# A change to a kernel

A Trainium2 kernel in raw Bass for eight cores. Each change is traced through the code before it is run; then its result is given, and at the end why.

## The inputs

From the reference program:

~~~python
D_MODEL = 1024
BATCH = 16
SEQ = 2048
DEPTH = 2
D_MIX = D_MODEL
HEAD_DIM = 64
ATTN_WIDTH = D_MIX // 2
N_ATTN_HEADS = ATTN_WIDTH // HEAD_DIM
GCONV_WIDTH = D_MIX // 4
CCONV_WIDTH = D_MIX - ATTN_WIDTH - GCONV_WIDTH
DILATED_PAIRS = ((128, 1), (512, 4), (2048, 16))
ATTN_BLOCK = 128
GCONV_K = 3
CCONV_K = 31
D_FF = 11 * D_MODEL // 4
IN_SPLITS = (ATTN_WIDTH, ATTN_WIDTH, ATTN_WIDTH,
             GCONV_WIDTH, GCONV_WIDTH, GCONV_WIDTH,
             CCONV_WIDTH, CCONV_WIDTH)
D_IN = sum(IN_SPLITS)
RMS_EPS = 1e-6
LN_EPS = 1e-5
kernel_name = "hybrid_dilated_attn_gconv_conformer_macaron"
def setup_inputs(seed: int = 0) -> dict:
    key = jax.random.key(seed)
    ks = jax.random.split(key, 20)
    f32 = jnp.float32
    def nrm(k, shape, fan_in):
        return jax.random.normal(k, shape, f32) * (fan_in ** -0.5)
    def gain(k, shape):
        return 1.0 + 0.01 * jax.random.normal(k, shape, f32)
    return {
        "x": jax.random.normal(ks[0], (BATCH, SEQ, D_MODEL), f32),
        "w_in": nrm(ks[1], (DEPTH, D_MODEL, D_IN), D_MODEL),
        "w_out": nrm(ks[2], (DEPTH, D_MIX, D_MODEL), D_MIX),
        "gconv_w": nrm(ks[3], (DEPTH, GCONV_K, GCONV_WIDTH), GCONV_K),
        "cconv_w": nrm(ks[4], (DEPTH, CCONV_K, CCONV_WIDTH), CCONV_K),
        "cconv_b": 0.01 * jax.random.normal(ks[5], (DEPTH, CCONV_WIDTH), f32),
        "cln_g": gain(ks[6], (DEPTH, CCONV_WIDTH)),
        "cln_b": 0.01 * jax.random.normal(ks[7], (DEPTH, CCONV_WIDTH), f32),
        "ffn1_wg": nrm(ks[8], (DEPTH, D_MODEL, D_FF), D_MODEL),
        "ffn1_wu": nrm(ks[9], (DEPTH, D_MODEL, D_FF), D_MODEL),
        "ffn1_wd": nrm(ks[10], (DEPTH, D_FF, D_MODEL), D_FF),
        "ffn2_wg": nrm(ks[11], (DEPTH, D_MODEL, D_FF), D_MODEL),
        "ffn2_wu": nrm(ks[12], (DEPTH, D_MODEL, D_FF), D_MODEL),
        "ffn2_wd": nrm(ks[13], (DEPTH, D_FF, D_MODEL), D_FF),
        "norm_ffn1": gain(ks[14], (DEPTH, D_MODEL)),
        "norm_mix": gain(ks[15], (DEPTH, D_MODEL)),
        "norm_ffn2": gain(ks[16], (DEPTH, D_MODEL)),
        "norm_final": gain(ks[17], (D_MODEL,)),
    }
~~~

## The kernel

This version passes the check below. Parts that the changes do not touch are left out, as marked.

~~~python
import contextlib
import numpy as np
import concourse.bass as bass
import concourse.mybir as mybir
from concourse.bass_utils import run_bass_kernel_spmd
F32 = mybir.dt.float32
BF16 = mybir.dt.bfloat16
ALU = mybir.AluOpType
AF = mybir.ActivationFunctionType
D = 1024
S = 2048
DFF = 2816
DIN = 2816
NCH = 8
NFC = 22
NT = 4
TS = 512
N_CORES = 8
SEQ_PER_CORE = 2
PL = 100
# ... lines 21 to 26 left out
class Prog:
# ... lines 28 to 33 left out
    def op(self, eng, fn, reads=(), writes=(), dma_key=None, nd=1):
        o = _Op()
        o.idx = len(self.ops)
        o.eng = eng
        o.fn = fn
        o.is_dma = dma_key is not None
        o.key = dma_key
        o.signal = False
        o.sigidx = 0
        o.count = 0
        deps = set()
        for s in reads:
            w = self.last_writer.get(s)
            if w is not None:
                deps.add(w)
        for s in writes:
            w = self.last_writer.get(s)
            if w is not None:
                deps.add(w)
            for r in self.readers.get(s, ()):
                deps.add(r)
        for s in reads:
            self.readers.setdefault(s, []).append(o.idx)
        for s in writes:
            self.readers[s] = []
            self.last_writer[s] = o.idx
        deps.discard(o.idx)
        if o.is_dma:
            c = self.dma_counts.get(dma_key, 0) + nd
            self.dma_counts[dma_key] = c
            o.count = c
        o.deps = deps
        self.ops.append(o)
        return o.idx
# ... lines 68 to 75 left out
    def emit(self, nc, final_wait_ops=()):
# ... lines 77 to 87 left out
        with contextlib.ExitStack() as st:
            sems = {e: st.enter_context(nc.semaphore("s_" + e)) for e in COMPUTE}
            dsems = {k: st.enter_context(nc.semaphore("d_" + str(k))) for k in self.dma_counts}
# ... lines 91 to 94 left out
            def run_stream(ename, eobj):
                waited = {}
                for o in streams.get(ename, []):
                    need = {}
                    for d in o.deps:
                        do = ops[d]
                        if do.is_dma:
                            sem, val, k = dsems[do.key], 16 * do.count, ("d", do.key)
                        else:
                            if self._skip(do, ename):
                                continue
                            sem, val, k = sems[do.eng], do.sigidx, ("c", do.eng)
                        if need.get(k, (None, 0))[1] < val:
                            need[k] = (sem, val)
                    for k, (sem, val) in need.items():
                        if waited.get(k, 0) >= val:
                            continue
                        waited[k] = val
                        eobj.wait_ge(sem, val)
                    ins = o.fn(eobj)
# ... lines 115 to 117 left out
                    elif o.signal:
                        ins.then_inc(sems[o.eng], 1)
# ... lines 120 to 124 left out
            def _(e):
                run_stream("sp", e)
            @block.tensor
            def _(e):
                run_stream("pe", e)
            @block.scalar
            def _(e):
                run_stream("act", e)
            @block.vector
            def _(e):
                run_stream("dve", e)
            @block.gpsimd
            def _(e):
                run_stream("pool", e)
def build_program(nseq, layers):
# ... lines 140 to 155 left out
    K = 1024
    ABYTES = 172 * K
    H_o, R_o, Y_o, SB0 = 64 * K, 96 * K, 96 * K, 128 * K
    with contextlib.ExitStack() as st:
        sb = lambda n, s, d: st.enter_context(nc.sbuf_tensor(n, s, d))
# ... lines 161 to 163 left out
        PAR = sb("PAR", [128, NPAR], F32)
        BIASB = sb("BIASB", [128, 12, 256], BF16)
        HALO = sb("HALO", [128, 4], BF16)
        IDF = sb("IDF", [128, 160], F32)
        IDB = sb("IDB", [128, 128], BF16)
        ONEB = sb("ONEB", [128, 128], BF16)
        ONEF = sb("ONEF", [128, 128], F32)
# ... lines 171 to 176 stand in the diff
        def rb(off, n):
            return A[:, off // 2: off // 2 + n]
        def rf(off, n):
            return A[:, off // 2: off // 2 + 2 * n].bitcast(F32)
        def ps(b):
            return ["P%d" % b]
        X = rf(0, NT * NCH * TS).rearrange("p (n c t) -> p n c t", n=NT, c=NCH)
        H = rb(H_o, NT * NCH * TS).rearrange("p (n c t) -> p n c t", n=NT, c=NCH)
        def xs(c, tt, n=1):
            return rg((tt * NCH + c) * 2 * K, 2 * K * n)
        def hs_(c, tt, n=1):
            return rg(H_o + (tt * NCH + c) * K, K * n)
        def tsl(tt):
            return slice(tt * TS, (tt + 1) * TS)
# ... lines 191 to 194 left out
        SQS = [rb(SQS_o + i * K, TS) for i in range(2)]
        RSTD = [rf(o, TS) for o in RSTD_o]
        SQF = rf(SQF_o, NCH * TS).rearrange("p (c t) -> p c t", c=NCH)
        def emission(P, plan):
            cnt = {"sg": 0, "zb": 0, "e": 0, "pt": 0, "ev": 0, "fb": 0, "cb": 0}
            def nxt(k, n):
                v = cnt[k] % n
                cnt[k] += 1
                return v
            P.op("sp", lambda e: e.dma_start(out=PAR[:], in_=par_d), writes=["PAR"], dma_key="cPAR")
            P.op("sp", lambda e: e.dma_start(out=IDF[:], in_=ident_d), writes=["IDF"], dma_key="cIDF")
# ... lines 206 to 211 stand in the diff
                i = q
                P.op("sp", lambda e, q=q, i=i: e.dma_start(
                    out=WS[i][:].rearrange("p a b -> p (a b)"), in_=mask_d[:, q * 1024:(q + 1) * 1024]),
                    writes=["WS%d" % i], dma_key="WS%d" % i)
                P.op("pool", lambda e, q=q, i=i: e.tensor_copy(
                    out=BIASB[:, q * 4:(q + 1) * 4, :],
                    in_=WS[i][:].rearrange("p a b -> p (a b)").rearrange("p (t c) -> p t c", t=4)),
                    reads=["WS%d" % i], writes=["BIASB"])
            def wload(n):
                src, nk = plan[n]
                i, j = n % NWS, n % NWB
                P.op("sp", lambda e, i=i, src=src, nk=nk: e.dma_start(out=WS[i][:, 0:nk, :], in_=src),
# ... lines 224 to 236 left out
            bg = []
            def bg_step(n=1):
                for _ in range(n):
                    if bg:
                        bg.pop(0)()
            def bg_drain():
                bg_step(len(bg))
            def norm_tiles(gcol0, tiles, final=None, folds="dve"):
# ... lines 245 to 264 left out
                def scale(tt, c, si):
                    dst = H[:, tt, c, :] if final is None else X[:, tt, c, :]
# ... lines 267 to 280 left out
                nop = lambda: None
                return (a["q"] + a["f"] + b["q"][0:2] + a["t"] + [b["q"][2]] + a["r"] + [b["q"][3], a["s"][0], b["f"][0], a["s"][1], b["f"][1],
                        a["s"][2], b["f"][2], a["s"][3], b["f"][3]] + a["s"][4:] + [nop, nop] + b["t"] + [nop, nop] + b["r"] + b["s"])
            def ffn(l, which, gcol0, after, early):
                Wg, Wu, Wd = wg_d[which][l], wu_d[which][l], wd_d[which][l]
                for half in range(2):
# ... lines 287 to 289 left out
                    for fc in range(NFC):
                        jg = wtile(Wg[fc], 8)
# ... lines 292 to 316 left out
                    for dc in range(NCH):
                        js = [wtile(Wd[dc, :, 0:8, :], 8), wtile(Wd[dc, :, 8:16, :], 8), wtile(Wd[dc, :, 16:22, :], 6)]
                        for tl, tt in enumerate(tiles):
                            by = 4 + nxt("ev", 2)
                            for pc_ in range(3):
                                fcs = list(range(pc_ * 8, min(NFC, pc_ * 8 + 8)))
                                def mmd(e, js=js, by=by, tl=tl, fcs=fcs):
                                    for fc in fcs:
                                        aoff = R_o + (fc * 1024 + tl * TS) * 2
                                        i = e.matmul(PS[by], lhsT=WB[js[fc // 8]][:, fc % 8, :], rhs=rb(aoff, TS),
                                                     start=(fc == 0), stop=(fc == NFC - 1))
                                    return i
                                areads = []
                                for fc in fcs:
                                    areads += rg(R_o + (fc * 1024 + tl * TS) * 2, TS * 2)
                                P.op("pe", mmd, reads=["WB%d" % js[pc_]] + areads, writes=ps(by))
                            P.op("dve", lambda e, by=by, dc=dc, tt=tt: e.scalar_tensor_tensor(
                                out=X[:, tt, dc, :], in0=PS[by], scalar=0.5, in1=X[:, tt, dc, :],
# ... lines 335 to 341 stand in the diff
                    for c in range(NCH):
                        i = e.matmul(PS[b], lhsT=WB[j][:, c, :], rhs=H[:, tt, c, :], start=(c == 0), stop=(c == NCH - 1))
                    return i
                P.op("pe", mm, reads=["WB%d" % j] + hs_(0, tt, NCH), writes=ps(b))
            def yoff(yc, tt):
                return Y_o + (yc * S + tt * TS) * 2
            CT_o = 96 * K
            GDG_o = 100 * K
# ... lines 350 to 358 stand in the diff
            def gconv_setup(l, j, ct_o=CT_o, gdg_o=GDG_o, gx_o=GT_o, gb_o=GB_o):
                pc = l * PL + 24 + j * 3
                DG = rb(gdg_o, 3 * 128).rearrange("p (k m) -> p k m", k=3)
                P.op("pool", lambda e: e.memset(HALO[:, 2 * j:2 * j + 2], 0.0), writes=["HALO%d" % j])
                P.op("dve", lambda e: e.tensor_tensor(
                    out=DG, in0=IDF[:, 0:128].unsqueeze(1).to_broadcast([128, 3, 128]),
                    in1=PAR[:, pc:pc + 3].unsqueeze(2).to_broadcast([128, 3, 128]), op=ALU.mult),
                    reads=["IDF", "PAR"], writes=rg(gdg_o, 768))
                def x(tt, jw, b):
                    go = gx_o[tt % len(gx_o)]
                    zproj(jw, tt, b)
                    P.op("act", lambda e: e.copy(out=rf(go, TS), in_=PS[b]), reads=ps(b), writes=rg(go, 2 * K))
# ... lines 371 to 384 left out
                def conv(tt, b):
                    go = gb_o[tt % len(gb_o)]
                    to = ct_o + (tt % 2) * 2 * K
                    T = rb(to, TS + 2)
                    def cv(e):
                        for k in range(3):
                            i = e.matmul(PS[b], lhsT=DG[:, k, :], rhs=T[:, k:k + TS], start=(k == 0), stop=(k == 2))
                        return i
                    P.op("pe", cv, reads=rg(gdg_o, 768) + rg(to, 2 * TS + 4), writes=ps(b))
                    yo = yoff(4 + j, tt)
                    P.op("dve", lambda e: e.tensor_tensor(out=rb(yo, TS), in0=PS[b], in1=rf(go, TS), op=ALU.mult),
                         reads=ps(b) + rg(go, 2 * K), writes=rg(yo, TS * 2))
                return x, c, g, conv
            def cconv_setup(l, j):
# ... lines 399 to 405 stand in the diff
                U = rb(U_o[j], S)
                def gate(tt, jw, b):
                    go = GT_o[tt % 2]
                    zproj(jw, tt, b)
                    P.op("act", lambda e: e.activation(out=rf(go, TS), in_=PS[b], func=AF.Tanh, scale=0.5),
                         reads=ps(b), writes=rg(go, 2 * K))
                def val(tt, jw, b):
                    go = GT_o[tt % 2]
                    zproj(jw, tt, b)
# ... lines 415 to 432 stand in the diff
                            for g in range(4):
                                i = e.matmul(PS[b][32 * g:32 * g + 32, :], lhsT=DG[:, g * 8 + q, :],
# ... lines 435 to 457 stand in the diff
                    P.op("pool", lambda e: e.tensor_tensor(out=RSC[:, tsl(tt)], in0=rf(so[0], TS), in1=rf(so[1], TS), op=ALU.add),
                         reads=rg(so[0], 2 * K) + rg(so[1], 2 * K), writes=rr)
                def stats(tt):
                    mr, rr = rg(MEAN_o + tt * 2 * K, 2 * K), rg(RSC_o + tt * 2 * K, 2 * K)
                    for b, src, sr in ((4, MEAN, mr), (5, RSC, rr)):
                        P.op("pe", lambda e, b=b, src=src: e.matmul(PS[b], lhsT=ONEF[:], rhs=src[:, tsl(tt)], start=True, stop=True),
# ... lines 464 to 470 stand in the diff
                         reads=mr, writes=rg(mo, 2 * K))
                    P.op("dve", lambda e: e.scalar_tensor_tensor(out=RSC[:, tsl(tt)], in0=PS[5], scalar=1.0 / 256, in1=rf(mo, TS),
                                                                 op0=ALU.mult, op1=ALU.subtract),
                         reads=ps(5) + rg(mo, 2 * K), writes=rr)
                def rs():
                    r = rg(RSC_o, 8 * K)
                    P.op("act", lambda e: e.activation(out=RSC, in_=RSC, func=AF.Ln, scale=1.0, bias=EPS[:, 1:2]), reads=r + ["EPS"], writes=r)
                    P.op("act", lambda e: e.activation(out=RSC, in_=RSC, func=AF.Exp, scale=-0.5), reads=r, writes=r)
                def apply(h, j):
                    t = slice(h * 1024, (h + 1) * 1024)
                    no = NRM_o[(2 * h + j) % 2]
                    NR = rf(no, 1024)
                    nr = rg(no, 4 * K)
                    P.op("dve", lambda e: e.tensor_tensor(out=NR, in0=V[j][:, t], in1=MEAN[:, t], op=ALU.subtract),
                         reads=rg(V_o[j] + h * 4 * K, 4 * K) + rg(MEAN_o + h * 4 * K, 4 * K), writes=nr)
                    P.op("dve", lambda e: e.tensor_tensor(out=NR, in0=NR, in1=RSC[:, t], op=ALU.mult),
                         reads=nr + rg(RSC_o + h * 4 * K, 4 * K), writes=nr)
                    yo = yoff(6 + j, 2 * h)
                    P.op("act", lambda e: e.activation(out=rb(yo, 1024), in_=NR, func=AF.Silu, bias=PAR[:, pbb + j:pbb + j + 1],
                                                       scale=PAR[:, pg + j:pg + j + 1]),
# ... lines 491 to 504 stand in the diff
                r, b = i // nb, i % nb
                if dil == 1:
                    return view[:, b * 128:(b + n) * 128]
                return view.rearrange("p (m r) -> p r m", r=dil)[:, r, b * 128:(b + n) * 128]
# ... lines 509 to 514 stand in the diff
                res = []
                state = {}
                def group(which, tt):
# ... lines 518 to 530 stand in the diff
                return res
# ... lines 532 to 538 stand in the diff
                def trs(e):
                    for k in range(8):
                        i = e.transpose(out=psb[:, k * 128:(k + 1) * 128], in_=tokset(VT, o, half * 8 + k), identity=IDB[:])
                    return i
                rd = rg(vo + half * 2 * K, 2 * K) if o == 0 else rg(vo, 4 * K)
                P.op("pe", trs, reads=rd + ["IDB"], writes=ps(b))
                P.op("act", lambda e: e.copy(out=VOB[slot].rearrange("p b (x f) -> p b x f", f=64)[:, :, 0:4:3, :],
                                             in_=psb.rearrange("p (b a f) -> p b a f", a=2, f=64)),
                     reads=ps(b), writes=rg(VO_o + 4 * K * slot, 4 * K))
            def attention(l, projs, fillers, late):
                units = []
                for t in range(4):
                    units.append((2, t, [(4 * t + j, 128) for j in range(4)], True))
                for r in range(4):
                    for p in range(2):
                        units.append((1, r, [(4 * r + 2 * p, 256), (4 * r + 2 * p + 1, 256 if p == 0 else 128)], p == 1))
# ... lines 555 to 601 stand in the diff
                    o, quad, blocks, last = units[u]
                    g0 = 6 * hp + 2 * (2 - o)
# ... lines 604 to 620 stand in the diff
                        for pi in sorted({st_[1] for st_ in steps}):
                            rd += rg(PT_o + 2 * K * pi, 2 * K)
                        for sl in sorted({(g0 + st_[0] // 8) % 4 for st_ in steps}):
                            rd += rg(VO_o + 4 * K * sl, 4 * K)
                        P.op("pe", f, reads=rd, writes=ps(4 + a))
                    if not last:
                        return
                    for a in range(2):
                        src = PS[4 + a]
                        sl = rg(ND_o[a], 8 * K)
                        if o == 2:
                            dst = ND[a].rearrange("p (m r) -> p r m", r=16)[:, 4 * quad:4 * quad + 4, :]
                            src = src.rearrange("p (r m) -> p r m", r=4)
                            P.op("dve", lambda e, dst=dst, src=src: e.tensor_copy(out=dst, in_=src), reads=ps(4 + a), writes=sl)
                            continue
                        if o == 1:
                            dst = ND[a].rearrange("p (m r) -> p r m", r=4)[:, quad, :]
                        else:
                            dst = ND[a][:, tsl(quad)]
# ... lines 640 to 644 left out
                def finish(hp, quad):
                    t = tsl(quad)
                    nr = [rg(ND_o[a] + quad * 2 * K, 2 * K) for a in range(2)]
                    ro = RC_o + (quad % 2) * 2 * K
                    R_, rr = rf(ro, TS), rg(ro, 2 * K)
                    Yv, yw = rb(yoff(hp, quad), TS), rg(yoff(hp, quad), K)
                    def ln(a):
                        dst, src = (R_[0:64, :], ND[0][64:128, t]) if a == 0 else (R_[64:128, :], ND[1][0:64, t])
                        P.op("act", lambda e: e.activation(out=dst, in_=src, func=AF.Ln), reads=nr[a], writes=rr)
                    def ex():
                        P.op("act", lambda e: e.activation(out=R_, in_=R_, func=AF.Exp, scale=-1.0), reads=rr, writes=rr)
                    def mul():
                        for a in range(2):
                            rows = slice(64 * a, 64 * a + 64)
# ... lines 659 to 665 stand in the diff
                scores(1)
                for n in range(80):
                    hp, u = n // 20, n % 20
                    values(n)
                    while u == 19 and fin:
                        fin.pop(0)()
                    if n + 2 < 80:
                        scores(n + 2)
                    if u != 19 and fin:
                        fin.pop(0)()
                    for _ in range(nfill.get(u, 0)):
                        if fillers:
                            fillers.pop(0)()
                    if u in side and hp + side[u][0] < 4:
                        transposes(hp + side[u][0], side[u][1])
                    for fn in late.get(n, ()):
                        fn()
            def mixer(l, after):
                Win = w_in_d[l]
                for tt in (2, 3):
# ... lines 686 to 714 stand in the diff
                    cc[j][0](2, wts[j][0], zb())
                    if j == 0:
                        gconv(0, cb())
                    bg_step(2)
                    cc[j][1](2, wts[j][1], zb())
                    if j == 0:
# ... lines 721 to 761 stand in the diff
                    if k == 0 and tt > 0:
                        st1["f"][3](tt - 1, 6 + nxt("fb", 2))
# ... lines 764 to 773 stand in the diff
                        jw = wtile(Wout[dc], 8)
                        for tt in (2 * half, 2 * half + 1):
                            b = nxt("zb", 4)
                            def mm(e, jw=jw, b=b, tt=tt):
                                for yc in range(NCH):
                                    i = e.matmul(PS[b], lhsT=WB[jw][:, yc, :], rhs=rb(yoff(yc, tt), TS),
# ... lines 780 to 791 left out
                bg_drain()
# ... lines 793 to 800 left out
            def program():
                order = [(s, l, k) for s in range(nseq) for l in layers for k in range(3)]
                goff = (0, 8, 16)
                def tail(s, tiles, nexts):
                    steps = norm_tiles(2 * PL, tiles, final=lambda tt: store_x(s, tt))
# ... lines 806 to 815 left out
                for n, (s, l, k) in enumerate(order):
                    if n + 1 < len(order) and order[n + 1][0] == s:
                        _, l2, k2 = order[n + 1]
# ... lines 819 to 833 left out
        _, plan = emission(Prog(), [])
        P = Prog()
        finals, _ = emission(P, plan)
        P.emit(nc, final_wait_ops=finals)
# ... lines 838 to 863 left out
    for tid in range(12):
# ... lines 865 to 878 left out
def kernel(**inputs):
    x = np.asarray(inputs["x"], np.float32)
    nb = x.shape[0]
# ... lines 882 to 892 left out
~~~

## The check

Each version is built for the chip and then run in the instruction-level simulator with its race detector on. The run must end, and the outputs must be finite and agree with the reference within bounds. A version can fail by a data race, a semaphore race, a deadlock, NaN or inf, wrong values, a read of memory that it has not written, or a refusal by the build. The simulator fills memory that was never written with NaN and refuses most reads of bytes that still belong to an earlier tile.

## Change 1, to the kernel above

~~~diff
--- before.py
+++ after.py
@@ -171,6 +171,7 @@
         EPS = sb("EPS", [128, 2], F32)
         PSUM = st.enter_context(nc.psum_tensor("psum", [128, 8, TS], F32))
         PS = [PSUM[:, i, :] for i in range(8)]
+        us_d = [nc.dram_tensor("ushift%d" % j, [128, 2080], BF16, kind="Internal").ap() for j in range(2)]
         xsp_d = nc.dram_tensor("xspill", [2, 128, NCH, TS], F32, kind="Internal").ap()
         def rg(off, nbytes):
             return ["R%d" % g for g in range(off // 1024, (off + nbytes - 1) // 1024 + 1)]
@@ -206,6 +207,10 @@
             P.op("pool", lambda e: e.tensor_copy(out=IDB[:], in_=IDF[:, 0:128]), reads=["IDF"], writes=["IDB"])
             P.op("pool", lambda e: e.memset(ONEB[:], 1.0), writes=["ONEB"])
             P.op("pool", lambda e: e.memset(ONEF[:], 1.0), writes=["ONEF"])
+            P.op("pool", lambda e: e.memset(rb(128 * K, 32), 0.0), writes=rg(128 * K, 64))
+            for j in range(2):
+                P.op("sp", lambda e, j=j: e.dma_start(out=us_d[j][:, 0:31], in_=rb(128 * K, 31)), reads=rg(128 * K, 62),
+                     writes=["US%d_0" % j], dma_key="US%d_0" % j)
             P.op("pool", lambda e: e.memset(EPS[:, 0:1], RMS_EPS), writes=["EPS"])
             P.op("pool", lambda e: e.memset(EPS[:, 1:2], LN_EPS), writes=["EPS"])
             for q in range(3):
@@ -335,7 +340,7 @@
                                 op0=ALU.mult, op1=ALU.add),
                                 reads=ps(by) + xs(dc, tt), writes=xs(dc, tt))
                             if dc > 0 or tl > 0:
-                                bg_step(2)
+                                bg_step(3)
                     bg_drain()
             def zproj(j, tt, b):
                 def mm(e):
@@ -350,9 +355,9 @@
             U_o = (101 * K, 105 * K)
             GT_o = (116 * K, 118 * K)
             GB_o = (109 * K, 170 * K)
-            DGC_o = (144 * K, 146 * K)
+            DGC_o = (120 * K, 122 * K)
             V_o = (128 * K, 136 * K)
-            UR_o = (148 * K, 32 * K)
+            UR_o = (144 * K, 32 * K)
             URW = 2080
             V = [rf(o, S) for o in V_o]
             UR = [rb(o, 4 * URW).rearrange("p (g x) -> p g x", g=4) for o in UR_o]
@@ -399,7 +404,7 @@
                 pc = l * PL + 30 + j * 32
                 pb = l * PL + 94 + j
                 DG = rb(DGC_o[j], 1024).rearrange("p (a m) -> p a m", m=32)
-                P.op("dve", lambda e: e.tensor_tensor(
+                diag = lambda: P.op("dve", lambda e: e.tensor_tensor(
                     out=DG, in0=IDF[:, 128:160].unsqueeze(1).to_broadcast([128, 32, 32]),
                     in1=PAR[:, pc:pc + 32].unsqueeze(2).to_broadcast([128, 32, 32]), op=ALU.mult),
                     reads=["IDF", "PAR"], writes=rg(DGC_o[j], 2 * K))
@@ -415,18 +420,17 @@
                     P.op("dve", lambda e: e.scalar_tensor_tensor(out=U[:, tsl(tt)], in0=rf(go, TS), scalar=1.0, in1=PS[b],
                                                                  op0=ALU.add, op1=ALU.mult),
                          reads=ps(b) + rg(go, 2 * K), writes=rg(U_o[j] + tt * K, K))
-                def pads():
-                    P.op("pool", lambda e: e.memset(UR[j][:, :, 0:32], 0.0),
-                         writes=rg(UR_o[j], 8 * URW) + ["UR%d_%d" % (j, t) for t in range(NT)])
-                def shift(tt):
+                def shift(h):
+                    ur = ["UR%d_%d" % (j, h)]
+                    P.op("sp", lambda e: e.dma_start(out=us_d[j][:, 31 + h * 1024:31 + (h + 1) * 1024], in_=U[:, h * 1024:(h + 1) * 1024]),
+                         reads=rg(U_o[j] + 2 * h * K, 2 * K), writes=["US%d_%d" % (j, h)], dma_key="US%d_%d" % (j, h))
+                    lo, hi = (0, 1052) if h == 0 else (1052, 2076)
                     def f(e):
-                        r = []
-                        for d in range(4):
-                            for g in range(4):
-                                r.append(e.dma_start(out=UR[j][32 * d:32 * d + 32, g, 31 - d + tt * TS:31 - d + (tt + 1) * TS],
-                                                     in_=U[32 * g:32 * g + 32, tsl(tt)]))
-                        return r
-                    P.op("sp", f, reads=rg(U_o[j] + tt * K, K), writes=["UR%d_%d" % (j, tt)], dma_key="UR%d_%d" % (j, tt), nd=16)
+                        return [e.dma_start(out=UR[j][:, g, lo:hi],
+                                            in_=bass.AP(us_d[j].tensor, 32 * g * URW + lo, [[1, 4], [URW, 32], [1, hi - lo]]))
+                                for g in range(4)]
+                    P.op("sp", f, reads=["US%d_0" % j, "US%d_%d" % (j, h)], writes=ur + (rg(UR_o[j], 8 * URW) if h == 0 else []),
+                         dma_key="UR%d_%d" % (j, h), nd=4)
                 def conv(tt, b):
                     def cv(e):
                         for q in range(8):
@@ -435,23 +439,23 @@
                                              rhs=UR[j][:, g, tt * TS + 4 * q:tt * TS + 4 * q + TS],
                                              start=(q == 0), stop=(q == 7), skip_group_check=True)
                         return i
-                    P.op("pe", cv, reads=rg(DGC_o[j], 2 * K) + rg(UR_o[j], 8 * URW) + ["UR%d_%d" % (j, t) for t in range(tt + 1)],
+                    P.op("pe", cv, reads=rg(DGC_o[j], 2 * K) + rg(UR_o[j], 8 * URW) + ["UR%d_%d" % (j, t) for t in range(tt // 2 + 1)],
                          writes=ps(b))
                     P.op("act", lambda e: e.activation(out=V[j][:, tsl(tt)], in_=PS[b], func=AF.Identity,
                                                        bias=PAR[:, pb:pb + 1], scale=1.0),
                          reads=ps(b) + ["PAR"], writes=rg(V_o[j] + tt * 2 * K, 2 * K))
-                return gate, val, pads, shift, conv
+                return gate, val, shift, conv, diag
             def cconv_ln(l):
                 pg = l * PL + 96
                 pbb = l * PL + 98
-                MEAN_o, RSC_o, SQV_o, NRM_o = 32 * K, 40 * K, 148 * K, (101 * K, 105 * K)
+                MEAN_o, RSC_o, SQV_o, NRM_o = 161 * K, 56 * K, 124 * K, (101 * K, 105 * K)
                 MEAN, RSC = rf(MEAN_o, S), rf(RSC_o, S)
                 def sums(tt):
                     vr = [rg(V_o[j] + tt * 2 * K, 2 * K) for j in range(2)]
                     mr, rr = rg(MEAN_o + tt * 2 * K, 2 * K), rg(RSC_o + tt * 2 * K, 2 * K)
                     P.op("pool", lambda e: e.tensor_tensor(out=MEAN[:, tsl(tt)], in0=V[0][:, tsl(tt)], in1=V[1][:, tsl(tt)], op=ALU.add),
                          reads=vr[0] + vr[1], writes=mr)
-                    so = [SQV_o + (2 * (tt % 2) + j) * 2 * K for j in range(2)]
+                    so = [SQV_o + j * 2 * K for j in range(2)]
                     for j in range(2):
                         P.op("act", lambda e, j=j: e.activation(out=rf(so[j], TS), in_=V[j][:, tsl(tt)], func=AF.Square),
                              reads=vr[j], writes=rg(so[j], 2 * K))
@@ -464,7 +468,7 @@
                              reads=sr + ["ONEF"], writes=ps(b))
                 def moments(tt):
                     mr, rr = rg(MEAN_o + tt * 2 * K, 2 * K), rg(RSC_o + tt * 2 * K, 2 * K)
-                    mo = SQV_o + (tt % 2) * 4 * K
+                    mo = NRM_o[0] + (tt % 2) * 2 * K
                     P.op("dve", lambda e: e.tensor_scalar(out=MEAN[:, tsl(tt)], in0=PS[4], scalar1=1.0 / 256, scalar2=None, op0=ALU.mult),
                          reads=ps(4), writes=mr)
                     P.op("act", lambda e: e.activation(out=rf(mo, TS), in_=MEAN[:, tsl(tt)], func=AF.Square),
@@ -491,14 +495,13 @@
                          reads=nr + ["PAR"], writes=rg(yo, 2 * K))
                 return sums, stats, moments, rs, apply
             DILS = (1, 4, 16)
-            QKV_o = (49 * K, 32 * K)
-            RC_o = 44 * K
+            QKV_o = (32 * K, 48 * K)
+            RC_o = 168 * K
             ND_o = (128 * K, 136 * K)
             VO_o, PT_o = 144 * K, 160 * K
             ND = [rf(o, S) for o in ND_o]
-            RC = rf(RC_o, 1024)
             VOB = [rb(VO_o + 4 * K * i, 2048).rearrange("p (b w) -> p b w", w=256) for i in range(4)]
-            PT = [rb(PT_o + 2 * K * i, 1024).rearrange("p (a w) -> p a w", a=2) for i in range(4)]
+            PT = [rb(PT_o + 2 * K * i, 1024).rearrange("p (k w) -> p k w", k=2) for i in range(4)]
             def tokset(view, o, i, n=1):
                 dil = DILS[o]
                 nb = 16 // dil
@@ -509,6 +512,10 @@
             def vones():
                 for i in range(4):
                     P.op("pool", lambda e, i=i: e.memset(VOB[i][:, :, 64:192], 1.0), writes=rg(VO_o + 4 * K * i, 4 * K))
+            def qzeros(i):
+                for a in range(2):
+                    P.op("pool", lambda e, a=a: e.memset(rb(QKV_o[i] + 4 * K * a, S)[64 - 64 * a:128 - 64 * a, :], 0.0),
+                         writes=rg(QKV_o[i] + 4 * K * a, 4 * K))
             def projections(l, hp):
                 Win = w_in_d[l]
                 base = QKV_o[hp % 2]
@@ -518,13 +525,19 @@
                     if tt == 0:
                         state["w"] = wtile(Win[4 * which + hp], 8)
                     b = 6 + nxt("fb", 2)
-                    off = base + which * 4 * K
-                    dst = rb(off, S)[:, tsl(tt)]
+                    off = base + (0, 8 * K, 12 * K)[which]
                     zproj(state["w"], tt, b)
-                    if tt % 2 == 0:
-                        P.op("act", lambda e: e.copy(out=dst, in_=PS[b]), reads=ps(b), writes=rg(off + tt * K, K))
-                    else:
-                        P.op("dve", lambda e: e.tensor_copy(out=dst, in_=PS[b]), reads=ps(b), writes=rg(off + tt * K, K))
+                    eng = "act" if tt % 2 == 0 else "dve"
+                    for a in range(2 if which == 0 else 1):
+                        if which == 0:
+                            rows = slice(64 * a, 64 * a + 64)
+                            dst, src, wr = rb(off + 4 * K * a, S)[rows, tsl(tt)], PS[b][rows, :], rg(off + 4 * K * a + tt * K, K)
+                        else:
+                            dst, src, wr = rb(off, S)[:, tsl(tt)], PS[b], rg(off + tt * K, K)
+                        if eng == "act":
+                            P.op("act", lambda e, dst=dst, src=src: e.copy(out=dst, in_=src), reads=ps(b), writes=wr)
+                        else:
+                            P.op("dve", lambda e, dst=dst, src=src: e.tensor_copy(out=dst, in_=src), reads=ps(b), writes=wr)
                 for which in (2, 1, 0):
                     for tt in range(NT):
                         res.append(lambda which=which, tt=tt: group(which, tt))
@@ -532,7 +545,7 @@
             def transposes(hp, g):
                 o, half = 2 - g // 2, g % 2
                 slot = (6 * hp + g) % 4
-                vo = QKV_o[hp % 2] + 8 * K
+                vo = QKV_o[hp % 2] + 12 * K
                 VT = rb(vo, S)
                 b = 6 + nxt("fb", 2)
                 psb = PS[b].bitcast(BF16)
@@ -555,47 +568,37 @@
                 for t in range(8):
                     units.append((0, t // 2, [(2 * t, 256), (2 * t + 1, 256 if t < 7 else 128)], t % 2 == 1))
                 fin = []
-                def krd(off, o, blocks):
+                def krd(off, o, blocks, m=1):
                     if o == 0:
                         lo, hi = blocks[0][0], min(16, blocks[-1][0] + 2)
-                        return rg(off + lo * 256, (hi - lo) * 256)
-                    return rg(off, 4 * K)
+                        return [x for a in range(m) for x in rg(off + a * 4 * K + lo * 256, (hi - lo) * 256)]
+                    return rg(off, 4 * K * m)
                 def scores(n):
                     hp, u = n // 20, n % 20
                     base = QKV_o[hp % 2]
-                    QT, KT = rb(base, S), rb(base + 4 * K, S)
+                    QZ, KT = rb(base, 2 * S).rearrange("p (a s) -> p a s", a=2), rb(base + 8 * K, S)
                     o, quad, blocks, _ = units[u]
                     sb_ = 2 * (n % 2)
                     pi = n % 4
-                    wid = sum(w for _, w in blocks)
+                    nb = 16 // DILS[o]
+                    tid = 2 * hp + 4 - 2 * o
                     def f(e):
-                        c0 = 0
+                        for k in range(2):
+                            if o == 2:
+                                bias = BIASB[:, tid:tid + 2, 0:128].unsqueeze(2).to_broadcast([128, 2, 2, 128])
+                            else:
+                                bias = BIASB[:, tid:tid + 2, :]
+                            e.matmul(PS[sb_ + k], lhsT=IDB[:], rhs=bias, start=True, stop=False, skip_group_check=True)
                         for m, (i, w) in enumerate(blocks):
-                            for a in range(2):
-                                rows = slice(a * 64, (a + 1) * 64)
-                                e.matmul(PS[sb_ + a][:, c0:c0 + w], lhsT=tokset(KT[rows, :], o, i),
-                                         rhs=tokset(QT[rows, :], o, i, w // 128), start=(m == 0), stop=False,
-                                         skip_group_check=True)
-                            c0 += w
-                        for a in range(2):
-                            tid = 2 * hp + a + 4 - 2 * o
-                            if o == 2:
-                                ins = e.matmul(PS[sb_ + a], lhsT=IDB[:],
-                                               rhs=BIASB[:, tid, 0:128].unsqueeze(1).to_broadcast([128, 4, 128]),
-                                               start=False, stop=True, skip_group_check=True)
-                            elif wid == 512:
-                                ins = e.matmul(PS[sb_ + a], lhsT=IDB[:],
-                                               rhs=BIASB[:, tid, :].unsqueeze(1).to_broadcast([128, 2, 256]),
-                                               start=False, stop=True, skip_group_check=True)
-                            else:
-                                for (c0, w) in ((0, 256), (256, 128)):
-                                    ins = e.matmul(PS[sb_ + a][:, c0:c0 + w], lhsT=IDB[:], rhs=BIASB[:, tid, 0:w],
-                                                   start=False, stop=True, skip_group_check=True)
+                            k, c0 = (m // 2, 128 * (m % 2)) if o == 2 else (m, 0)
+                            r, b = i // nb, i % nb
+                            q = QZ if o == 0 else QZ.rearrange("p a (m r) -> p a r m", r=DILS[o])[:, :, r, :]
+                            ins = e.matmul(PS[sb_ + k].rearrange("p (a q) -> p a q", a=2)[:, :, c0:c0 + w], lhsT=tokset(KT, o, i),
+                                           rhs=q[:, :, b * 128:b * 128 + w], start=False, stop=True, skip_group_check=True)
                         return ins
-                    P.op("pe", f, reads=krd(base, o, blocks) + krd(base + 4 * K, o, blocks) + ["IDB", "BIASB"],
+                    P.op("pe", f, reads=krd(base, o, blocks, 2) + krd(base + 8 * K, o, blocks) + ["IDB", "BIASB"],
                          writes=ps(sb_) + ps(sb_ + 1))
-                    P.op("act", lambda e: e.activation(out=PT[pi][:, :, 0:wid], in_=PSUM[:, sb_:sb_ + 2, 0:wid],
-                                                       func=AF.Exp, scale=0.125),
+                    P.op("act", lambda e: e.activation(out=PT[pi], in_=PSUM[:, sb_:sb_ + 2, :], func=AF.Exp, scale=0.125),
                          reads=ps(sb_) + ps(sb_ + 1), writes=rg(PT_o + 2 * K * pi, 2 * K))
                 def values(n):
                     hp, u = n // 20, n % 20
@@ -604,17 +607,16 @@
                     for a in range(2):
                         steps = []
                         if o == 0 and quad > 0 and blocks[0][0] % 4 == 0:
-                            steps.append((blocks[0][0] - 1, (n - 1) % 4, 384, 128, 0))
-                        c0 = 0
-                        for (i, w) in blocks:
+                            steps.append((blocks[0][0] - 1, (n - 1) % 4, 1, 128, 128, 0))
+                        for m, (i, w) in enumerate(blocks):
+                            k, c0 = (m // 2, 128 * (m % 2)) if o == 2 else (m, 0)
                             wv = w if not (o == 0 and i % 4 == 3) else 128
-                            steps.append((i, n % 4, c0, wv, (i % 4) * 128))
-                            c0 += w
+                            steps.append((i, n % 4, k, c0, wv, (i % 4) * 128))
                         first = blocks[0][0] % 4 == 0
                         def f(e, a=a, steps=steps, first=first):
-                            for m, (i, pi, c0, w, d0) in enumerate(steps):
+                            for m, (i, pi, k, c0, w, d0) in enumerate(steps):
                                 ins = e.matmul(PS[4 + a][:, d0:d0 + w], lhsT=VOB[(g0 + i // 8) % 4][:, i % 8, a * 128:(a + 1) * 128],
-                                               rhs=PT[pi][:, a, c0:c0 + w], start=(first and m == 0), stop=(m == len(steps) - 1),
+                                               rhs=PT[pi][:, k, a * 256 + c0:a * 256 + c0 + w], start=(first and m == 0), stop=(m == len(steps) - 1),
                                                skip_group_check=True)
                             return ins
                         rd = []
@@ -659,7 +661,7 @@
                             P.op("dve", lambda e, rows=rows, a=a: e.tensor_tensor(out=Yv[rows, :], in0=ND[a][rows, t], in1=R_[rows, :],
                                                                                   op=ALU.mult),
                                  reads=nr[a] + rr, writes=yw)
-                    return [lambda: (ln(0), ln(1)), lambda: (ex(), mul())]
+                    return [lambda: (ln(0), ln(1), ex()), mul]
                 nfill = {19: 2, 0: 1, 1: 1, 2: 1, 3: 1, 5: 1, 7: 1, 9: 1, 11: 1, 13: 1, 15: 1}
                 side = {1: (0, 2), 4: (0, 3), 8: (0, 4), 10: (0, 5), 12: (1, 0), 14: (1, 1)}
                 scores(0)
@@ -686,29 +688,30 @@
                     P.op("sp", lambda e, tt=tt: e.dma_start(out=xsp_d[tt - 2], in_=X[:, tt, :, :]),
                          reads=xs(0, tt, NCH), writes=["DX%d" % tt], dma_key="XS%d" % tt)
                 def reload(tt):
-                    P.op("sp", lambda e: e.dma_start(out=X[:, tt, :, :], in_=xsp_d[tt - 2]),
+                    P.op("act", lambda e: e.dma_start(out=X[:, tt, :, :], in_=xsp_d[tt - 2]),
                          reads=["DX%d" % tt], writes=xs(0, tt, NCH), dma_key="XR%d" % tt)
-                bg.extend(norm_tiles(l * PL + 8, [2, 3], folds="pool"))
+                bg.extend(norm_tiles(l * PL + 8, [2, 3], folds="dve"))
                 cc = [cconv_setup(l, j) for j in range(2)]
-                gx, gc, gb, gconv = gconv_setup(l, 0)
                 zb = lambda: nxt("zb", 4)
                 cb = lambda: 4 + nxt("cb", 2)
-                def pair(j, tts, extra=()):
-                    gate, val, pads, shift, conv = cc[j]
+                def pair(j):
+                    gate, val = cc[j][0:2]
                     jg, jv = wtile(Win[20 + j], 8), wtile(Win[18 + j], 8)
-                    for tt in tts:
-                        gate(tt, jg, zb())
-                        bg_step(2)
-                    for tt in tts:
-                        val(tt, jv, zb())
-                        bg_step(2)
-                pair(0, (0, 1))
-                pair(1, (0, 1))
+                    for fn, jw in ((gate, jg), (val, jv)):
+                        for tt in (0, 1):
+                            fn(tt, jw, zb())
+                            bg_step(2)
+                pair(0)
+                pair(1)
+                gx, gc, gb, gconv = gconv_setup(l, 0)
+                cc[0][4]()
+                cc[1][4]()
                 jx, jc, jb = wtile(Win[16], 8), wtile(Win[14], 8), wtile(Win[12], 8)
                 for fn, jw in ((gx, jx), (gc, jc), (gb, jb)):
                     for tt in (0, 1):
                         fn(tt, jw, zb())
                         bg_step(2)
+                cc[0][2](0)
                 wts = []
                 for j in range(2):
                     wts.append((wtile(Win[20 + j], 8), wtile(Win[18 + j], 8)))
@@ -721,41 +724,36 @@
                         gconv(1, cb())
                     bg_step(2)
                 bg_drain()
+                cc[1][2](0)
                 for j in range(2):
-                    cc[j][2]()
-                    for tt in range(3):
-                        cc[j][3](tt)
-                for j in range(2):
+                    cc[j][3](0, cb())
                     cc[j][0](3, wts[j][0], zb())
                     cc[j][1](3, wts[j][1], zb())
-                    cc[j][3](3)
+                    cc[j][2](1)
                 jx, jc, jb = wtile(Win[16], 8), wtile(Win[14], 8), wtile(Win[12], 8)
-                order = [(gx, jx, 2), (gx, jx, 3), (gc, jc, 2), (gc, jc, 3), (gb, jb, 2), (gb, jb, 3)]
-                convs = [(0, 0), (0, 1), (0, 2), (1, 0), (1, 1), (0, 3), (1, 2), (1, 3)]
-                for n, (j, tt) in enumerate(convs):
-                    cc[j][4](tt, cb())
-                    if n in (0, 1, 2, 3, 4, 6):
-                        fn, jw, t2 = order.pop(0)
-                        fn(t2, jw, zb())
-                gconv(2, zb())
-                gconv(3, zb())
                 sums, stats, moments, rs, apply = cconv_ln(l)
-                nop = lambda: None
-                bg.extend([lambda: sums(0), lambda: sums(1), nop, lambda: stats(0), lambda: (moments(0), sums(2)), lambda: stats(1),
-                           lambda: (moments(1), sums(3)), nop, lambda: stats(2), lambda: moments(2), lambda: stats(3), lambda: moments(3),
-                           rs] + [lambda h=h, j=j: apply(h, j) for h in range(2) for j in range(2)] + [vones])
+                conv = lambda j, tt: (lambda: cc[j][3](tt, cb()))
+                for fn in [conv(0, 1), lambda: gx(2, jx, zb()), conv(1, 1), lambda: sums(0), lambda: gx(3, jx, zb()),
+                           lambda: gc(2, jc, zb()), lambda: gc(3, jc, zb()), conv(0, 2), lambda: gb(2, jb, zb()), conv(1, 2),
+                           lambda: sums(1), lambda: gb(3, jb, zb()), conv(0, 3), lambda: gconv(2, zb()), conv(1, 3), lambda: sums(2),
+                           lambda: gconv(3, zb())]:
+                    fn()
+                qzeros(0)
                 projs = [projections(l, hp) for hp in range(4)]
-                for fn in projs[0]:
+                steps = [lambda: stats(0), lambda: (moments(0), sums(3)), lambda: stats(1), lambda: moments(1), lambda: stats(2),
+                         lambda: moments(2), lambda: stats(3), lambda: (moments(3), rs()), None, lambda: apply(0, 0), lambda: apply(0, 1),
+                         lambda: apply(1, 0)]
+                for fn, step in zip(projs[0], steps):
                     fn()
-                    bg_step(2)
-                bg_drain()
-                transposes(0, 0)
-                transposes(0, 1)
+                    if step is not None:
+                        step()
+                apply(1, 1)
+                qzeros(1)
                 fillers = projs[1] + projs[2] + projs[3]
                 st1 = {}
                 def g1(k, tt):
                     if k == 0 and tt == 0:
-                        st1["f"] = gconv_setup(l, 1, 49 * K, 61 * K, (53 * K, 55 * K), (57 * K, 59 * K))
+                        st1["f"] = gconv_setup(l, 1, 32 * K, 44 * K, (36 * K, 38 * K), (40 * K, 42 * K))
                     if tt == 0:
                         st1[k] = wtile(Win[(17, 15, 13)[k]], 8)
                     st1["f"][k](tt, st1[k], 6 + nxt("fb", 2))
@@ -764,10 +762,13 @@
                 for tt in range(NT):
                     for k in range(3):
                         fillers.append(lambda k=k, tt=tt: g1(k, tt))
+                vones()
+                transposes(0, 0)
+                transposes(0, 1)
                 for _ in range(2):
                     fillers.pop(0)()
-                attention(l, projs, fillers, {76: [lambda: st1["f"][3](3, 6 + nxt("fb", 2))], 77: [lambda: reload(3)]})
-                reload(2)
+                attention(l, projs, fillers, {76: [lambda: st1["f"][3](3, 6 + nxt("fb", 2))], 78: [lambda: reload(2)]})
+                reload(3)
                 Wout = w_out_d[l]
                 for half in range(2):
                     for dc in range(NCH):
~~~

### Trace

1. Hunks in order.
- H1 adds DRAM tensors `us_d[j]`, [128, 2080] bf16.
- H2 zeroes 32 bf16 columns at 128K and DMAs 31 of them to `us_d[j][:, 0:31]`, name `US%d_0`.
- H3 changes `bg_step(2)` to 3 in `ffn`.
- H4 moves `DGC_o` to 120K/122K and `UR_o[0]` to 144K.
- H5 defers the DG build as `diag`.
- H6 drops `pads`; `shift(h)` goes U → `us_d` → UR with a hand-built source pattern.
- H7 changes conv's read names; MEAN 161K, RSC 56K, SQV 124K, `mo` 101K/103K.
- H8 moves QKV to 32K/48K and RC to 168K, and relabels PT.
- H9 adds `qzeros`; Q becomes two zero-padded copies, K at +8K, V at +12K.
- H10 rewrites `scores` and `values` (banks 0 to 3, 4 to 5).
- H11 moves `ex` in `finish`.
- H12 reorders `mixer`; `reload` goes to "act"; g1 scratch moves to 32K to 44K.

2. Source pattern of the UR DMA. It is `[[1, 4], [URW, 32], [1, hi - lo]]` at offset `32*g*URW + lo`, so partition 32d+p, column x reads `us[32g+p, x+d]`. Since `us[c, 31+t] = U[c, t]`, this is U[x+d-31]. The removed code put U[t] at column 31-d+t, the same map. Source element counts are 4·32 = 128 rows. The overlap is on the DRAM source, and the Trainium skill, DMA: Bandwidth & Descriptors, allows a source to repeat; each destination element is named once.

3. Who writes the `us` columns read? H2 writes 0 to 30, `shift(0)` writes 31 to 1054, `shift(1)` writes 1055 to 2078. For h=0 the highest read is 1051+3 = 1054. For h=1 the reads span 1052 to 2075+3 = 2078, under both names `US_0` and `US_1`. Column 2079 is unwritten and unread. The H2 DMA and the `shift(0)` store share name and key `US%d_0`, so the store waits for 16 and the reader for 32, with one DMA in flight at a time.

4. Conv coverage. Tile tt reads columns up to tt·512+28+511: 539, 1051, 1563, 2075. Tiles 0 and 1 fit in 0:1052 and name `UR_0` (`range(tt // 2 + 1)`); tiles 2 and 3 name `UR_0` and `UR_1`. All four DMAs of a key count, `nd=4`, 64 per call, and the wait is for the full count.

5. The h=1 DMA writes only `UR%d_1`, not the region names. Is it ordered after older users of those bytes? Its columns interleave in R144 to R160 (j=0) and R32 to R48 (j=1). The h=0 DMA, earlier on "sp", declares `rg(UR_o[j], 8 * URW)`, so the sp sequencer has already waited for the spill reads of X tiles 2 and 3 and older readers before h=1 issues. Concurrent `conv(j,0)` reads columns below 540, disjoint from 1052 upward. Later writers (`qzeros(0)`, `vones`) wait on `conv(j,3)`, which waited on `UR_1`. On the next layer, the `us` stores wait on the recorded readers.

6. U order. `shift(0)` reads U tiles 0 and 1, written by `val` in `pair`; `shift(1)` follows `val(3)`, with `val(2)` earlier. `gate(3)` and `val(3)` use GT 118K back to back. `gx(0), gx(1)` use GT after both `val` pairs and `gc` consumes them before `gate(2)`; `gx(2), gx(3)` come after the last `val`. The lines of `c` and `g` are left out. `gb(2)` rewrites `gb_o[0]` after `gconv(0)`.

7. Weight slots. `wts` holds four `wtile` results across both tiles, as before; `pair` holds two. NWB and `wtile` are left out. The sequence 20,18,21,19,16,14,12,20,18,21,19,16,14,12 keeps the same lifetimes.

8. New addresses while live. UR[0] ends at 147456+16640 = 164096, below MEAN at 161K = 164864. MEAN ends at 169K = 173056, below GB 170K; RC 168K to 172K ends at ABYTES and is first written in attention, after `apply` and `gconv(3)`. UR[1] ends at 32768+16640 = 49408, below RSC 56K. DGC 120K to 124K and SQV 124K to 128K lie in Y (96K to 128K): chunks 6 and 7, written by `apply` only after every conv and after `sums(3)`. Chunk 4 (112K to 116K) is free for `gconv`; chunk 5 is written by g1. `mo` at 101K reuses U after both shifts, by region name.

9. `sums` shares one SQV pair across tt; act writes wait on pool reads through region names. `sums(0)` follows `conv(0,0)` and `conv(1,0)`, `sums(2)` follows `conv(1,2)`, `sums(3)` follows `conv(1,3)`. `stats` and `moments` alternate on banks 4 and 5; projections use 6 and 7. `rs` follows `moments(3)`.

10. Q zeros. `qzeros(0)` clears rows 64:128 of 32K to 36K and rows 0:64 of 36K to 40K after `conv(1,3)`; projections write only the other rows. K 40K and V 44K to 48K overwrite UR[1] later in program order. `qzeros(1)` covers 48K to 56K, below RSC; K and V of hp 1 overwrite RSC after `apply(1,1)`. hp 2 and hp 3 reuse the zeros. The two pool memsets are writes only.

11. Does g1 clobber hp 2 at 32K to 45K? Two fillers pop first, then 10 per hp over u=0 to 15 and 2 at u=19. projs[1] ends at n=15, before `scores(20)` at n=18; projs[3] ends at n=55; g1 starts at n=59. `scores(59)` was issued at n=57, and the last hp 2 transpose at u=10. `transposes(hp+1, 0)` at u=12 needs V, popped in the first four. g1 ends at n=75, conv 3 at n=76. `reload(2)` (32K to 48K) at n=78 follows it; `reload(3)` (48K to 64K) follows `scores(79)`.

12. PSUM flags in `scores`. The bias matmul has `start=True` over all 512 columns and 128 partitions of each bank, so every bit is set and the score matmuls add. For o=2 the bias is [128,2,2,128], laid out (a, c0 half, 128), matching output `[:, :, c0:c0+w]` of the (a, 256) view. The Trainium skill, PSUM — Partial Sum Buffer, says strided outputs set bits on addressed columns and merely slow the matmul. Each output is at most 512 columns in one bank. `tid+2` peaks at 6+4+2 = 12, in range. Where w=128 the unread half holds bias only, so Exp reads written bytes; its values come from left-out mask lines.

13. Values. Zero-padded Q over 128 rows yields head a alone. PT index `a*256+c0` matches. The carry step `(…, 1, 128, 128, 0)` reads PT at k=1, columns 128:256 of the previous unit's second block, which has w=256. `vones` now precedes the first transposes and follows `conv(0,3)`.

14. `reload` on act: the printed `is_dma` path is engine-independent; lines 115 to 117 are left out. `finish` keeps ln, ex, mul in order, and RC alternates by quad. `folds="dve"` is the default argument.

15. No fault follows from the printed lines. The riskiest access is the h=1 UR DMA without region names, closed by `writes=ur + (rg(UR_o[j], 8 * URW) if h == 0 else [])` on the earlier sp op. A pass is expected.

Verdict before the run: it passes the check (chance of passing: 72 in 100).

### Result

The version failed with a data race.

~~~text
RaceCondition: Serialization hazard (Pool instruction with Q7 core 4 writing SBUF partitions 64-79 then Pool instruction with Q7 core 0 writing SBUF partitions 64-79): the earlier instruction is Pool instruction #181 and engine Pool is only synchronized with Pool instructions through #179 when the current instruction issues; two Q7 cores both reading, or both writing, the same 16 SBUF partitions at the same time can corrupt data and hang the Pool engine (seen on trn2 hardware). Make the Pool engine wait for the earlier instruction's completion before it issues the current one.
Earlier instruction:
I-46037 :  PL TensorTensor out=[dt.float32@A_set+15360:[[44032, 128], [1, 512]]] in=[dt.float32@A_set+31744:[[44032, 128], [1, 512]], dt.float32@A_set+32256:[[44032, 128], [1, 512]]] op=AluOpType.add  update:S[s_pool]++1
Current instruction:
I-46040 :  PL Memset out=[dt.bfloat16@A_set+5652480:[[88064, 64], [1, 2048]]] mode=Const constant=0  update:S[s_pool]++1
~~~

## Trying a fix

The earlier instruction, #181, is the add in `sums(2)`: its output, float element 15360, is 60K, tile 2 of RSC, and its inputs lie at 124K and 126K. It covers 128 partitions, so core 4 writes 64-79. The current memset's offset 5652480 is 64 x 88064 + 16384: partition 64, byte 32K, the first memset of `qzeros(0)`. Cores count from an operand's start partition, so core 0 writes 64-79 there. Pool is synchronized only through #179. The added slice `[64 - 64 * a:128 - 64 * a, :]` set this off; the 128-partition add in `sums(3)` would meet the reverse change, and `qzeros(1)` repeats the slip. A repair can use one core mapping or Pool waits. Zeroing both Q copies on all partitions suits, because both calls precede the projections that write their live rows.

~~~diff
--- before.py
+++ after.py
@@ -514,7 +514,5 @@
                     P.op("pool", lambda e, i=i: e.memset(VOB[i][:, :, 64:192], 1.0), writes=rg(VO_o + 4 * K * i, 4 * K))
             def qzeros(i):
-                for a in range(2):
-                    P.op("pool", lambda e, a=a: e.memset(rb(QKV_o[i] + 4 * K * a, S)[64 - 64 * a:128 - 64 * a, :], 0.0),
-                         writes=rg(QKV_o[i] + 4 * K * a, 4 * K))
+                P.op("pool", lambda e: e.memset(rb(QKV_o[i], 2 * S), 0.0), writes=rg(QKV_o[i], 8 * K))
             def projections(l, hp):
                 Win = w_in_d[l]
~~~

Every printed Pool operand now starts at partition 0, so core 4 keeps partitions 64-79 before, during and after the zeroing. The memset covers 32K to 40K or 48K to 56K, the same region names as before, below RSC at 56K; the extra rows hold nothing live and are written by later projections. No space is added. The remaining risk is a second fault behind the first, likely in scratch addresses on left-out lines or the relabelled attention. Chance of passing: 85 in 100.

The patched version passed the check.

The run confirms that zeroing from partition 0 passes the simulator's check; the patched version was not run on a chip. The patch cures the fault, in `qzeros(1)` as well, and keeps the padded Q copies. It gives up the separate memset per copy: the first Q copy's projections now wait for one memset over 8K, which also clears rows that they overwrite. The printed lines show no further place to mend.

## Why change 1 failed

The deciding rule comes from the message: two Q7 cores writing the same 16 partitions at once is a hazard, even where, as here, the bytes are disjoint. The Trainium skill, GPSIMD Engine Reference, agrees that consecutive Pool instructions are no barrier between cores.

The add and the memset share no region name, so `Prog.op` records no dependency between them. Before the change every printed Pool operand started at partition 0. Each core kept its own partitions, and such a pair with disjoint bytes needed no wait.

The message reports corruption and hangs seen on trn2; a chip was not run.

The trace in hindsight. Step 10 visited the faulty lines and closed them with "The two pool memsets are writes only." It checked addresses and program order, and never listed the memset's neighbours on Pool. The printed order `conv(1, 3)`, `sums(2)`, `gconv(3, zb())`, `qzeros(0)` puts full-width adds just ahead of it.

The slice `[64 - 64 * a:128 - 64 * a, :]` was the sign: every other printed Pool instruction starts at partition 0. The first sentence of step 15, "No fault follows from the printed lines", is false: the slice, the adds and their order are all printed. That step ranked another access as riskiest, and its expectation of a pass was not met. The addresses and filler counts of steps 3, 4, 8 and 11 recount correctly, and the patched version passed with no second fault showing.

To carry over. In a Pool compute instruction the cores are counted from the operand's start partition. Where two such instructions both read, or both write, the same 16 partitions through different cores, as operands that start at partitions 0 and 64 can, check that the later one is ordered after the earlier one's completion, even where the bytes are disjoint. A dependency tracker keyed on byte regions records no dependency for such a pair when their regions differ.
